# Two-layer trunk: gated recurrence, gated linear attention, grouped attention and MLP

A Trainium2 kernel in Tile, and a series of changes to it. Each change is traced through the code, then its result is given.

The kernel runs two layers over 512 tokens whose 1024 features are held as eight 128-row blocks; the last layer keeps only tokens 256 to 511. Each tile of `weight` comes in by DMA and is split into a high and a low F32R part, and `gemm` sums three products per block in one PSUM tile of `ps_mm`. A layer computes a linear recurrence (`lru_*`), gated linear attention (`gla`, four heads, two directions) and grouped attention, merges the three with gates into `m`, and ends with an output projection and an MLP. Temporaries rotate through the slots of the pools `t2`, `t1`, `g2`, `sm` and the two PSUM pools, and Tile orders the engines by the data each instruction reads and writes. Generators in `tasks` are stepped by `tick()` inside the matrix products, so that modulation work is traced between them.

## The inputs

The reference program's inputs, by name, type and shape:

~~~text
x: float32 [1, 256, 1024]
c: float32 [1, 1024]
ctx: float32 [1, 256, 1024]
c_ctx: float32 [1024]
mod_w: float32 [2, 1024, 6144]
mod_b: float32 [2, 6144]
norm1_g: float32 [2, 1024]
norm2_g: float32 [2, 1024]
w_in: float32 [2, 1024, 9760]
conv_w: float32 [2, 4, 1024]
conv_b: float32 [2, 1024]
lru_a_w: float32 [2, 2, 16, 64, 64]
lru_a_b: float32 [2, 2, 1024]
lru_x_w: float32 [2, 2, 16, 64, 64]
lru_x_b: float32 [2, 2, 1024]
lru_lambda: float32 [2, 2, 1024]
gla_gate_w: float32 [2, 2, 16, 512]
gla_gate_b: float32 [2, 2, 512]
gla_norm_g: float32 [2, 256]
q_norm_g: float32 [2, 128]
k_norm_g: float32 [2, 128]
w_branch: float32 [2, 3, 1024, 1024]
w_out: float32 [2, 1024, 1024]
mlp_w1: float32 [2, 1024, 4096]
mlp_w2: float32 [2, 4096, 1024]
~~~

## The kernel

This version passes the check below. Parts that the changes do not touch are left out, as marked.

~~~python
from contextlib import ExitStack
import concourse.bass as bass
import concourse.tile as tile
from concourse import mybir
from concourse._compat import with_exitstack
F32 = mybir.dt.float32
F32R = mybir.dt.float32r
U32 = mybir.dt.uint32
AF = mybir.ActivationFunctionType
ALU = mybir.AluOpType
PSUM = bass.MemoryType.PSUM
D = 1024
KT = 8
T = 512
EPS = 1e-6
NT2, NT1 = 10, 15
LYS0, LYS1 = (3, 2, 2, 1, 0), (3, 2, 2, 1, 0)
MG = (0, 0, 4, 8, 8), (0, 0, 4, 8, 8)
QORD = "q0mmfq1mmmfummm", "q0mmfq1mmmmmmf"
WSPB, EBB, G2B, WRB = 3, 1, 3, 3
NSPL = 5
WQ = 1
E_KC, E_QC, E_O, E_NEW, E_DEC, E_K, E_V, E_KT, E_PT = "V", "S", "S", "S", "G", "S", "S", "V", "V"
E_LYH, E_LXH, E_LXL = "S", "S", "V"
PMM = 4
NHP = 800
GZP, G0P = 2, 6
AHEAD = 800
L_SM, L_PT = 4.0, 1.5
M_A, M_S = 300, 2.0
NDVE = (0, 2, 5)
NL = 2
O_LX, O_LY, O_GQ, O_GK, O_GV, O_GR, O_GZ = 0, 1024, 2048, 2560, 3072, 4096, 5120
O_AQ, O_AK, O_AV, O_BG = 5152, 6176, 6432, 6688
PCOLS = {}
# ... lines 36 to 40 left out
NPAR = _n
def weight_order(l):
# ... lines 43 to 45 left out
    def head(h):
        return ([("in", O_GK + 128 * h), ("in", O_GQ + 128 * h)]
                + [("tok", O_GV + 256 * h, j) for j in range(4) if h % 2 == 0]
                + [("in", O_GR + 256 * h), ("in", O_GR + 256 * h + 128)])
    def merge(b, i):
        return [("br", b, i), ("in", O_BG + 1024 * b + 128 * i)]
    for h in range(2):
        o += head(h)
# ... lines 54 to 65 left out
    for c in range(5):
        if c < 4:
            o += [("w1", 8 * c + i) for i in range(8)]
        if c > 0:
            o += [("w2", c - 1, i) for i in range(8)]
    return o
class Tokens:
    def __init__(self, t, first):
        self.t, self.first = t, first
    def __getitem__(self, key):
        p, k, s = key
        return self.t[p, k, s.start - self.first:(T if s.stop is None else s.stop) - self.first]
@with_exitstack
def trunk_kernel(ctx: ExitStack, tc: tile.TileContext, out: bass.AP, d: dict):
    nc = tc.nc
    V, S, G, P = nc.vector, nc.scalar, nc.gpsimd, nc.tensor
    const = ctx.enter_context(tc.tile_pool(name="const", bufs=1))
    wraw = ctx.enter_context(tc.tile_pool(name="wraw", bufs=WRB))
    wsp = ctx.enter_context(tc.tile_pool(name="wsp", bufs=WSPB))
    hp = ctx.enter_context(tc.tile_pool(name="hp", bufs=1))
    yp = ctx.enter_context(tc.tile_pool(name="yp", bufs=2))
    bigp = ctx.enter_context(tc.tile_pool(name="bigp", bufs=1))
    lp = ctx.enter_context(tc.tile_pool(name="lp", bufs=1))
    t2 = ctx.enter_context(tc.tile_pool(name="t2", bufs=NT2))
    t1 = ctx.enter_context(tc.tile_pool(name="t1", bufs=NT1))
    g2 = ctx.enter_context(tc.tile_pool(name="g2", bufs=G2B))
    sm = ctx.enter_context(tc.tile_pool(name="sm", bufs=2))
    ps_mm = ctx.enter_context(tc.tile_pool(name="ps_mm", bufs=PMM, space=PSUM))
    ps_mx = ctx.enter_context(tc.tile_pool(name="ps_mx", bufs=8 - PMM, space=PSUM))
    def tmp():
        return t2.tile([128, 512], F32, name="t2")
    def gtmp():
        return g2.tile([128, 512], F32, name="g2")
    def tmp1(dt=F32, shape=(128, 256)):
        return t1.tile(list(shape), dt, name="t1")
    def rsqrt(dst, src, scale, eps):
        n = src.shape[-1]
        V.tensor_scalar(dst, src, scale, eps, op0=ALU.mult, op1=ALU.add)
        G.tensor_tensor(dst, dst, mhalf[:, :n], op=ALU.pow)
    def cp(e):
        return {"V": V.tensor_copy, "S": S.copy, "G": G.tensor_copy}[e]
    def mx():
        return ps_mx.tile([128, 512], F32, name="mx")
    ident = const.tile([128, 128], F32, name="ident")
    masks = const.tile([128, 2, 128], F32, name="masks")
    rmask = const.tile([128, 512], F32, name="rmask")
    par = const.tile([128, NL, NPAR], F32, name="par")
    cs = const.tile([128, KT, 32], F32, name="cs")
    ones = const.tile([128, 128], F32, name="ones")
    meanc = const.tile([128, 1], F32, name="meanc")
    epsc = const.tile([128, 1], F32, name="epsc")
    G.memset(cs, 0.0)
    c8 = const.tile([128, KT, 2], F32, name="c8")
    nc.sync.dma_start(c8, d["cs"])
    nc.sync.dma_start(ident, d["ident"])
    mhalf = const.tile([128, 16], F32, name="mhalf")
# ... lines 122 to 125 left out
    pick = const.tile([128, 2, 32], F32, name="pick")
# ... lines 127 to 129 left out
    def pc(l, name, a=0, n=None):
        lo, hi = PCOLS[name]
        return par[:, l, lo + a:hi if n is None else lo + a + n]
    th = const.tile([128, KT, 2], F32, name="th")
    S.activation(th, c8, AF.Tanh, scale=0.5)
    V.scalar_tensor_tensor(th, th, 1.0, c8, op0=ALU.add, op1=ALU.mult)
    V.tensor_scalar(cs[:, :, 0:2], th, 0.5, None, op0=ALU.mult)
    def load_x():
        x = bigp.tile([128, KT, T], F32, name="big")
        for k in range(0, KT, 2):
            nc.sync.dma_start(x[:, k:k + 2, :], d["xt"][:, k:k + 2, :])
        return x
# ... lines 142 to 144 left out
    def weight(*key, hi=None, lo=None, ahead=AHEAD):
        with tc.high_priority(ahead):
            r = wraw.tile([128, 1024], F32, name="wraw")
            nc.sync.dma_start(r, d["wt"][order[key]])
            wh = wsp.tile([128, 1024], F32R, name="wh")
            wl = wsp.tile([128, 1024], F32R, name="wl")
            if hi == "V":
                V.tensor_copy(wh, r)
            else:
                S.copy(wh, r)
            (G if lo == "G" else V).tensor_tensor(wl, r, wh.bitcast(F32), op=ALU.subtract)
        return wh, wl
    clock = [0.0]
    tasks = []
    busy = [False]
    def mm(o, a, b, **kw):
        clock[0] += b.shape[-1] * (4 if b.dtype == F32 else 1) / 2400
        P.matmul(o, a, b, **kw)
    def tp(o, a):
        clock[0] += a.shape[-1] * 2 / 2400
        P.transpose(o, a, ident)
    def step(t):
        busy[0] = True
        try:
            t[0] = clock[0] + next(t[1])
        except StopIteration:
            tasks.remove(t)
        busy[0] = False
    def tick():
        while not busy[0] and tasks:
            t = min(tasks, key=lambda t: t[0])
            if t[0] > clock[0]:
                break
            step(t)
    def spawn(gen):
        tasks.append([clock[0], gen])
    def finish(done=lambda: not tasks):
        while not done():
            t = min(tasks, key=lambda t: t[0])
            clock[0] = max(clock[0], t[0])
            step(t)
    done = set()
    def need(l, *us):
        finish(lambda: all((l, u) in done for u in us))
    def chain(*gens):
        for g in gens:
            yield from g
    def gemm(w, xh, xl, c0, c1=T):
        wh, wl = (a.rearrange("p (k m) -> p k m", k=8) for a in w)
        n = c1 - c0
        ps = ps_mm.tile([128, 512], F32, name="mm")
        for k in range(KT):
            a, b = xh[:, k, c0:c1], xl[:, k, c0:c1]
            tick()
            mm(ps[:, :n], wh[:, k, :], a, start=k == 0, stop=False)
            mm(ps[:, :n], wh[:, k, :], b, start=False, stop=False)
            mm(ps[:, :n], wl[:, k, :], a, start=False, stop=k == KT - 1)
        return ps[:, :n]
    def gemm_pair(w, xx, high):
        wh, wl = (a.rearrange("p (k m) -> p k m", k=8) for a in w)
        ps = ps_mm.tile([128, 512], F32, name="mm")
        for k in range(KT):
            tick()
            mm(ps, wh[:, k, :], xx(k), start=k == 0, stop=False)
            mm(ps[:, :256], wl[:, k, :], xx(k)[:, high, :], start=False, stop=k == KT - 1)
        return ps
    def gemm_tok(l, c, hh, hl, ts):
        ps = {t: ps_mm.tile([128, 512], F32, name="mm") for t in ts}
        for j in range(4):
            wh, wl = (a.rearrange("p (k m) -> p k m", k=2) for a in weight(l, "tok", c, j))
            for t in ts:
                s = slice(128 * t, 128 * t + 128)
                for i in range(2):
                    k = 2 * j + i
                    tick()
                    mm(ps[t], hh[:, k, s], wh[:, i, :], start=k == 0, stop=False)
                    mm(ps[t], hh[:, k, s], wl[:, i, :], start=False, stop=False)
                    mm(ps[t], hl[:, k, s], wh[:, i, :], start=False, stop=k == KT - 1)
        return ps
    def split_to(hi, lo, src):
        S.copy(hi, src)
        V.tensor_tensor(lo, src, hi.bitcast(F32), op=ALU.subtract)
    modT = [lp.tile([128, 48, 2], F32, name=f"modT{l}") for l in range(NL)]
    def mod_cols(l, n, terms, nk, dsts):
        ps = mx()
        for k in range(nk):
            w, r = terms(k)
            for j in range(4):
                mm(ps[32 * j:32 * j + 32, :n], w, r(n * j), start=k == 0, stop=k == nk - 1)
        sb = tmp1()
        S.copy(sb[:, :n], ps[:, :n])
        yield 0.0
        pt = mx()
# ... lines 238 to 241 left out
        q = 4 // len(dsts)
        for h, o in enumerate(dsts):
            dst = modT[l][:, o:o + q * m, :].rearrange("p (j i) b -> p j i b", j=q)
            bia = pc(l, "modb", o, q * m).rearrange("p (j i) -> p j i", j=q).unsqueeze(3).to_broadcast([128, q, m, 2])
            V.tensor_tensor(dst, src[:, q * h:q * h + q], bia, op=ALU.add)
    def mods(l, us, pace, nd=KT):
        halves = [(u, j) for u in us for j in range(2)]
        def load(u, j, k):
            with tc.high_priority(M_A):
                t = tmp()
                nc.sync.dma_start(t, d["mod_w"][l, u][:, k, 512 * j:512 * j + 512])
            return t
        def turn():
            if last:
                for _ in last[0]:
                    pass
                if last[2]:
                    done.add((l, last[1]))
# ... lines 260 to 285 left out
    def mod_load(l, u, h, tag):
        t = yp.tile([128, KT, 2, 256], F32, name="modw", tag=tag)
        src = d["mod_w"][l, u]
        if u < 2:
            nc.sync.dma_start(t, src.rearrange("p k (h c) -> p k h c", h=2)[:, :, :, 256 * h:256 * h + 256])
        else:
            nc.sync.dma_start(t.rearrange("p k h c -> p k (h c)"), src[:, :, 512 * h:512 * h + 512])
        return t
    def mod_half(l, u, h, t):
        dsts = (4 * u + 2 * h, 8 + 4 * u + 2 * h) if u < 2 else (8 * u + 4 * h, 8 * u + 4 * h + 2)
        for _ in mod_cols(l, 128, lambda k: (cs[:, k, :], lambda c: t[:, k, c // 256, c % 256:c % 256 + 128]), KT,
                          dsts):
            pass
    def norm_stats(x, c0, c1=T):
        n = c1 - c0
        nt = n // 128
        acc = tmp()
        S.activation(acc[:, :n], x[:, 0, c0:c1], AF.Square)
        for k in range(1, KT):
            sq = tmp()
            S.activation(sq[:, :n], x[:, k, c0:c1], AF.Square)
            V.tensor_tensor(acc[:, :n], acc[:, :n], sq[:, :n], op=ALU.add)
# ... lines 308 to 310 left out
        rs = sm.tile([128, 4], F32, name="rs")
        rsqrt(rs[:, :nt], ps[:, :nt], 1.0 / D, EPS)
        pb = mx()
        for t in range(nt):
            dg = tmp1()
            V.tensor_scalar(dg[:, :128], ident, rs[:, t:t + 1], None, op0=ALU.mult)
            P.matmul(pb[:, 128 * t:128 * t + 128], ones, dg[:, :128], start=True, stop=True)
        sb = tmp()
        S.copy(sb[:, :n], pb[:, :n])
        return pb, sb
    def norm_mul(l, which):
        a = sm.tile([128, 8, 2], F32, name="amul")
        g = pc(l, "n1" if which == 1 else "n2").unsqueeze(2).to_broadcast([128, 8, 2])
        h = hp.tile([128, KT, 2, T], F32R, name="h")
        return (h[:, :, 0, :], h[:, :, 1, :], a, g, h)
    def norm_apply(l, which, x, c0, c1, st, hn, ks):
        n = c1 - c0
        sh0, sc0 = (0, 8) if which == 1 else (24, 32)
        hh, hl, a, g = hn[:4]
        k0, k1, s0, s1 = ks[0], ks[-1] + 1, c0 // 256, c1 // 256
        V.scalar_tensor_tensor(a[:, k0:k1, s0:s1], modT[l][:, sc0 + k0:sc0 + k1, s0:s1], 1.0, g[:, k0:k1, s0:s1],
                               op0=ALU.add, op1=ALU.mult)
        for k in ks:
            h = tmp()
            if k % 2:
                G.tensor_tensor(h[:, :n], x[:, k, c0:c1], st[1][:, :n], op=ALU.mult)
            else:
                V.tensor_tensor(h[:, :n], x[:, k, c0:c1], st[0][:, :n], op=ALU.mult)
            for s in range(s0, s1):
                c = slice(256 * s - c0, 256 * s - c0 + 256)
                sc, sh = a[:, k, s:s + 1], modT[l][:, sh0 + k, s:s + 1]
                if k in NDVE:
                    V.tensor_scalar(h[:, c], h[:, c], sc, sh, op0=ALU.mult, op1=ALU.add)
                else:
                    S.activation(h[:, c], h[:, c], AF.Identity, scale=sc, bias=sh)
            split_to(hh[:, k, c0:c1], hl[:, k, c0:c1], h[:, :n])
    hn1 = norm_mul(0, 1)
    mq = [mod_load(0, q // 2, q % 2, ("yh", "yl")[q % 2]) for q in range(WQ)]
    first = [weight(0, "in", O_LY + 128 * i, hi="V", ahead=0) for i in range(2)]
    mq += [mod_load(0, q // 2, q % 2, ("yh", "yl")[q % 2]) for q in range(WQ, 4)]
    st = norm_stats(x1, 0)
# ... lines 352 to 354 left out
    c2 = const.tile([128, NL, 2, 16], F32, name="c2")
    lam = const.tile([128, NL, 16], F32, name="lam")
    la = const.tile([128, NL, 16], F32, name="la")
    lb = const.tile([128, NL, 16], F32, name="lb")
    lc = const.tile([128, NL, 16], F32, name="lc")
# ... lines 360 to 376 left out
    habx = const.tile([128, NL, 32], F32, name="habx")
# ... lines 378 to 380 left out
    for l in range(NL):
# ... lines 382 to 389 left out
        def ytiles(tag):
            if last:
                y = yp.tile([128, KT, T], F32R, name="yp", tag=tag)
                return Tokens(y, 0), Tokens(y, 256)
            return (Tokens(yp.tile([128, KT, T], F32R, name="yh"), 0), Tokens(yp.tile([128, KT, T], F32R, name="yl"), 0))
        y1h, y1l = ytiles("yh")
        ge = {}
        ws_ = [yp.tile([128, 4, 2, T], F32, name="lru", tag=t) for t in ("yh", "yl")]
        ws_.append((yp if last else bigp).tile([128, 4, 2, T], F32, name="lru", tag="yl" if last else "big"))
        def gate_y(i):
            w = first[i] if l == 0 and i < 2 else weight(l, "in", O_LY + 128 * i, hi=E_LYH)
            ps = gemm(w, hh, hl, c0)
            ge[i] = x[:, i, :256] if last else tmp()
            S.activation(ge[i], ps, AF.Gelu_apprx_tanh)
        xcs = {}
        def lru_conv(i):
            ps = gemm(weight(l, "in", O_LX + 128 * i, hi=E_LXH, lo=E_LXL, ahead=AHEAD if l or i > 1 else 0), hh, hl, 0)
            xc = xcs[i] = tmp()
            S.activation(xc, ps, AF.Identity, scale=pc(l, "cw", 8 + i, 1), bias=pc(l, "cb", i, 1))
            x3, p3 = (a.rearrange("p (s t) -> p s t", s=2) for a in (xc, ps))
            for k, (a, b) in ((0, (1, 256)), (2, (0, 255)), (3, (0, 254))):
                V.scalar_tensor_tensor(x3[:, :, a:b], p3[:, :, a + k - 1:b + k - 1], pc(l, "cw", 8 * k + i, 1),
                                       x3[:, :, a:b], op0=ALU.mult, op1=ALU.add)
        def lru_gates(i):
            xc = xcs.pop(i)
            gw = sm.tile([128, 4, 128], F32, name="gw")
# ... lines 416 to 426 left out
        def lru_decay(i):
            rt = ws_[0][:, i % 4]
            for dd in range(2):
                c2m = c2[:, l, 0, 8 * dd + i:8 * dd + i + 1]
                S.activation(rt[:, dd, :], rt[:, dd, :], AF.Exp, scale=c2m, bias=c2m)
        def lru_scan(i):
            rt, tt, ix = (t[:, i % 4] for t in ws_)
            for dd in range(2):
                a, u, h = rt[:, dd, :], tt[:, dd, :], ix[:, dd, :]
                V.scalar_tensor_tensor(u, a, 1.0, u, op0=ALU.add, op1=ALU.mult)
                V.tensor_tensor(u, u, h, op=ALU.mult)
                if dd == 0:
                    V.tensor_tensor_scan(h, a, u, 0.0, op0=ALU.mult, op1=ALU.add)
                else:
                    V.tensor_tensor_scan(h[:, 255::-1], a[:, 255::-1], u[:, 255::-1], 0.0, op0=ALU.mult, op1=ALU.add)
                    V.tensor_tensor_scan(h[:, 511:255:-1], a[:, 511:255:-1], u[:, 511:255:-1], h[:, 0:1],
                                         op0=ALU.mult, op1=ALU.add)
            y = rt[:, 0, c0:]
            V.tensor_tensor(y, ix[:, 0, c0:], ix[:, 1, c0:], op=ALU.add)
            V.tensor_tensor(y, y, ge[i], op=ALU.mult)
            split_to(y1h[:, i, c0:], y1l[:, i, c0:], y)
        def gla_z():
            wz = tmp1(F32, (128, KT, 32))
            nc.sync.dma_start(wz, d["wz"][l])
            wzs = t2.tile([128, KT, 64], F32R, name="wzs", tag="t2")
            split_to(wzs[:, :, :32], wzs[:, :, 32:], wz)
            pz = mx()
            for k in range(KT):
                def hi():
                    P.matmul(pz[:64, :], wzs[:, k, :], hh[:, k, :], start=k == 0, stop=k == KT - 1)
                if k == 0:
                    hi()
                P.matmul(pz[:32, :], wzs[:, k, :32], hl[:, k, :], start=False, stop=False)
                if k:
                    hi()
            zt = tmp()
            zs = t2.tile([128, 512], F32R, name="zs", tag="t2")
            S.copy(zt[:32, :], pz[32:64, :])
            V.tensor_tensor(zt[:32, :], pz[:32, :], zt[:32, :], op=ALU.add)
            S.copy(zs[:32, :], zt[:32, :])
            S.copy(zs[64:96, :], zt[:32, :])
            V.tensor_tensor(zs[32:64, :], zt[:32, :], zs[:32, :].bitcast(F32), op=ALU.subtract)
            return zs
        def c64(t):
            return t.rearrange("p (c t) -> p c t", c=8)
        def gla_gates(h):
            gts = []
            eb = sm.tile([128, 2, 512], F32, name="eb", bufs=EBB)
            gwr = tmp1(F32, (128, 2, 128))
            nc.sync.dma_start(gwr[:96], d["glaw"][l, :, :, 128 * h:128 * h + 128])
            gws = tmp1(F32R, (128, 2, 128))
            S.copy(gws[:96], gwr[:96])
            V.tensor_tensor(gws[64:96], gwr[64:96], gws[64:96].bitcast(F32), op=ALU.subtract)
            for dd in range(2):
                pg = mx()
                P.matmul(pg, gws[:96, dd, :], zs[:96, :], start=True, stop=True)
                bz = pc(l, "gb", 4 * dd + h, 1)
                e, g = eb[:, dd, :], tmp()
                S.activation(e, pg, AF.Abs, bias=bz)
                V.tensor_scalar(g, pg, bz, 0.0, op0=ALU.add, op1=ALU.min)
                gts.append((e, g))
            S.activation(eb, eb, AF.Exp, scale=-1.0)
            S.activation(eb, eb, AF.Ln, bias=1.0)
            bs = []
            for dd, (e, g) in enumerate(gts):
                V.tensor_tensor(g, g, e, op=ALU.subtract)
                if dd == 0:
                    V.tensor_tensor_scan(e, rmask, g, 0.0, op0=ALU.mult, op1=ALU.add)
                else:
                    V.tensor_tensor_scan(e[:, ::-1], rmask, g[:, ::-1], 0.0, op0=ALU.mult, op1=ALU.add)
                bs.append(e)
            return bs
        LYS = LYS0, LYS1
        ly = iter(range(8))
        for j in range(LYS[l][0]):
            gate_y(next(ly))
        lru_conv(0)
        for i in range(0, 8, 2):
            lru_conv(i + 1)
# ... lines 506 to 509 left out
            for j in range(2):
                lru_decay(i + j)
            tt = ws_[1][:, i % 4:i % 4 + 2]
            S.activation(tt, tt, AF.Sqrt, scale=0.25, bias=epsc)
            for j in range(LYS[l][i // 2 + 1]):
                gate_y(next(ly))
            for j in range(2):
                lru_scan(i + j)
            if i == GZP:
                zs = gla_z()
            if i == G0P:
                gates0 = gla_gates(0)
        hg = sm.tile([128, 2], F32, name="hg")
        V.tensor_scalar(hg, pc(l, "gng"), 0.5, None, op0=ALU.mult)
        y2h, y2l = ytiles("yl")
        v2 = {}
        def gla(h):
            bs = gla_gates(h) if h else gates0
            pk = gemm(weight(l, "in", O_GK + 128 * h), hh, hl, 0)
            k_ = tmp()
            cp(E_K)(k_, pk)
            pq = gemm(weight(l, "in", O_GQ + 128 * h), hh, hl, c0)
            q_ = tmp()
            S.activation(q_[:, c0:], pq, AF.Copy, scale=128.0 ** -0.5)
            if h % 2 == 0:
                for t, ps in gemm_tok(l, O_GV + 256 * h, hh, hl, range(4)).items():
                    for a in range(2):
                        v2[h + a, t] = tmp1()
                        cp(E_V)(v2[h + a, t], ps[:, 256 * a:256 * a + 256])
            v_ = [v2.pop((h, t)) for t in range(4)]
            lo = c0 // 64
            nq = 8 - lo
            t0 = c0 // 128
            st = [[None] * 4 for _ in range(2)]
            pts, qhs = [], []
            for dd in range(2):
                b = c64(bs[dd])
                il, im = (63, 31) if dd == 0 else (0, 32)
                f0, f1 = (0, 1) if dd == 0 else (1, 0)
                bl = b[:, :, il:il + 1]
                bm = b[:, lo:, im:im + 1]
                e2, e1 = tmp(), tmp()
                V.tensor_tensor(c64(e2), bl.to_broadcast([128, 8, 64]), b, op=ALU.subtract)
                S.activation(e2, e2, AF.Exp, scale=1.0 / 16)
                S.activation(e1, bs[dd], AF.Exp, scale=1.0 / 16)
                e1p = e1.rearrange("p (t f c) -> p t f c", t=4, f=2)
                dec = sm.tile([128, 4, 2], F32, name="dec")
                cp(E_DEC)(dec, e1p[:, :, :, il])
                e2p = e2.rearrange("p (t f c) -> p t f c", t=4, f=2)
                kp = k_.rearrange("p (t f c) -> p t f c", t=4, f=2)
                qp = q_.rearrange("p (t f c) -> p t f c", t=4, f=2)
                kh = e2
                khp = kh.rearrange("p (t f c) -> p t f c", t=4, f=2)
                V.tensor_tensor(khp, kp, e2p, op=ALU.mult)
                kc = tmp1(F32, (128, 4, 64))
                cp(E_KC)(kc, khp[:, :, f0, :])
                V.tensor_tensor(khp[:, :, f0, :], kc, dec[:, :, f1].unsqueeze(2).to_broadcast([128, 4, 64]),
                                op=ALU.mult)
                decp = sm.tile([128, 4], F32, name="decp")
                V.tensor_tensor(decp, dec[:, :, 0], dec[:, :, 1], op=ALU.mult)
                qh = e1
                qhp = qh.rearrange("p (t f c) -> p t f c", t=4, f=2)
                V.tensor_tensor(qhp[:, t0:], qp[:, t0:], e1p[:, t0:], op=ALU.mult)
                qc = tmp1(F32, (128, 4, 64))
                cp(E_QC)(qc[:, t0:], qhp[:, t0:, f1, :])
                V.tensor_tensor(qhp[:, t0:, f1, :], qc[:, t0:],
                                dec[:, t0:, f0].unsqueeze(2).to_broadcast([128, 4 - t0, 64]), op=ALU.mult)
                qhs.append(qh)
                em, en = tmp(), tmp()
                V.tensor_tensor(c64(em)[:, lo:], b[:, lo:], bm.to_broadcast([128, nq, 64]), op=ALU.subtract)
                S.activation(en[:, c0:], em[:, c0:], AF.Exp, scale=-1.0 / 16)
                S.activation(em[:, c0:], em[:, c0:], AF.Exp, scale=1.0 / 16)
                V.tensor_tensor(em[:, c0:], em[:, c0:], q_[:, c0:], op=ALU.mult)
                V.tensor_tensor(en[:, c0:], en[:, c0:], k_[:, c0:], op=ALU.mult)
                psc = mx()
                for t in range(t0, 4):
                    c = slice(128 * t, 128 * t + 128)
                    P.matmul(psc[:, c], en[:, c], em[:, c], start=True, stop=True)
                for t in range(t0, 4):
                    P.matmul(psc[64 * f0:64 * f0 + 64, 128 * t + 64 * f1:128 * t + 64 * f1 + 64],
                             kc[:, t, :], qc[:, t, :], start=True, stop=True)
                pt = tmp().rearrange("p (t c) -> p t c", t=4)
                G.memset(pt[:, t0:], 0.0)
                V.copy_predicated(pt[:, t0:, :], masks[:, dd:dd + 1, :].to_broadcast([128, 4 - t0, 128]).bitcast(U32),
                                  psc.rearrange("p (t c) -> p t c", t=4)[:, t0:, :])
                pts.append(pt)
                seq = (0, 1, 2, 3) if dd == 0 else (1, 0, 3, 2)
                pkt = mx()
                for t in seq[:3]:
                    P.transpose(pkt[:, 128 * t:128 * t + 128], kh[:, 128 * t:128 * t + 128], ident)
                kt = tmp()
                if dd == 0:
                    cp(E_KT)(kt[:, :384], pkt[:, :384])
                else:
                    S.copy(kt[:, :256], pkt[:, :256])
                    S.copy(kt[:, 384:], pkt[:, 384:])
                cur = None
                for j, t in enumerate(seq):
                    st[dd][t] = cur
                    if j == 3:
                        break
                    pu = mx()
                    P.matmul(pu[:, :256], kt[:, 128 * t:128 * t + 128], v_[t], start=True, stop=True)
                    new = tmp1()
                    if cur is None:
                        cp(E_NEW)(new, pu[:, :256])
                    else:
                        V.scalar_tensor_tensor(new, cur, decp[:, t:t + 1], pu[:, :256], op0=ALU.mult, op1=ALU.add)
                    cur = new
            pt = tmp().rearrange("p (t c) -> p t c", t=4)
            V.tensor_tensor(pt[:, t0:], pts[0][:, t0:], pts[1][:, t0:], op=ALU.add)
            ss = sm.tile([128, 4], F32, name="gss")
            rs = sm.tile([128, 4], F32, name="grs")
            on = [tmp1() for _ in range(4 - t0)]
            for t in range(t0, 4):
                c = slice(128 * t, 128 * t + 128)
                po = mx()
                mm = [(pt[:, t, :], v_[t])]
                mm += [(qhs[dd][:, c], st[dd][t]) for dd in range(2) if st[dd][t] is not None]
                for j, (a, b) in enumerate(mm):
                    P.matmul(po[:, :256], a, b, start=j == 0, stop=j == len(mm) - 1)
                o = on[t - t0]
                S.activation(o, po[:, :256], AF.Square, accum_out=ss[:, t:t + 1])
                cp(E_O)(o, po[:, :256])
            rsqrt(rs[:, t0:], ss[:, t0:], 1.0 / 256, EPS)
            for t in range(t0, 4):
                o = on[t - t0]
                V.tensor_scalar(o, o, rs[:, t:t + 1], None, op0=ALU.mult)
            for j in range(2):
                pr = gemm(weight(l, "in", O_GR + 256 * h + 128 * j), hh, hl, c0)
                y = tmp()
                S.activation(y[:, c0:], pr, AF.Tanh, scale=0.5)
                V.scalar_tensor_tensor(y[:, c0:], y[:, c0:], 1.0, pr, op0=ALU.add, op1=ALU.mult)
                po = mx()
                for t in range(t0, 4):
                    P.transpose(po[:, 128 * t:128 * t + 128], on[t - t0][:, 128 * j:128 * j + 128], ident)
                V.scalar_tensor_tensor(y[:, c0:], po[:, c0:], hg[:, j:j + 1], y[:, c0:],
                                       op0=ALU.mult, op1=ALU.mult)
                split_to(y2h[:, 2 * h + j, c0:], y2l[:, 2 * h + j, c0:], y[:, c0:])
        m = None
        def merge(b, i, yh, yl):
            pb = gemm(weight(l, "br", b, i), yh, yl, c0)
            pg = gemm(weight(l, "in", O_BG + 1024 * b + 128 * i), hh, hl, c0)
            g = gtmp()
            S.activation(g[:, c0:], pg, AF.Tanh, scale=0.5)
            if b == 0:
                V.scalar_tensor_tensor(m[:, i, :], g[:, c0:], 1.0, pb, op0=ALU.add, op1=ALU.mult)
            else:
                V.scalar_tensor_tensor(g[:, c0:], g[:, c0:], 1.0, pb, op0=ALU.add, op1=ALU.mult)
                V.tensor_tensor(m[:, i, :], m[:, i, :], g[:, c0:], op=ALU.add)
            if b == 2:
                split_to(mh[:, i, c0:], ml[:, i, c0:], m[:, i, :])
        m = x[:, :, :256] if last else bigp.tile([128, KT, T], F32, name="big")
        for h in range(4):
            gla(h)
            for i in range(MG[l][h], MG[l][h + 1]):
                merge(0, i, y1h, y1l)
        rt_ = tmp().rearrange("p (a b) -> p a b", a=4)
        nc.sync.dma_start(rt_, d["ropeg"][l])
        cst = tmp().rearrange("p (a b c) -> p a b c", a=2, b=2)
        nc.sync.dma_start(cst, d["ropec"])
        tab = [tmp().rearrange("p (a b c) -> p a b c", a=2, b=2) for _ in range(2)]
        for a in range(2):
            for b in range(2):
                V.tensor_tensor(tab[a][:, b], cst[:, b],
                                rt_[:, 2 * a + b:2 * a + b + 1, :].to_broadcast([128, 2, 128]), op=ALU.mult)
        def rope(dst, src, a, t):
            tw = tmp1()
            s3 = src.rearrange("p (h x) -> p h x", h=2)
            d3 = dst.rearrange("p (h x) -> p h x", h=2)
            s5 = src.rearrange("p (q f x) -> p q f x", q=4, f=2)
            t5 = tw.rearrange("p (q f x) -> p q f x", q=4, f=2)
            sn = tab[a][:, 1, t].rearrange("p (q f x) -> p q f x", q=2, f=2)
            for h in range(2):
                V.tensor_tensor(t5[:, 2 * h:2 * h + 2], s5[:, 2 * h:2 * h + 2, ::-1, :], sn, op=ALU.mult)
            V.tensor_tensor(d3, s3, tab[a][:, 0, t].unsqueeze(1).to_broadcast([128, 2, 128]), op=ALU.mult)
            V.tensor_tensor(dst, dst, tw, op=ALU.add)
        ssk = sm.tile([128, 8], F32, name="ssk")
# ... lines 688 to 697 left out
        rsk = sm.tile([128, 8], F32, name="rsk")
# ... lines 699 to 718 left out
        def gqa_q(j):
            qT = []
            ssq = sm.tile([128, 4, 4 - t0], F32, name="ssq")
# ... lines 722 to 744 left out
            rs = sm.tile([128, 4, 4 - t0], F32, name="rsq")
            rsqrt(rs.rearrange("p a b -> p (a b)"), ssq.rearrange("p a b -> p (a b)"), 1.0, 128.0 * EPS)
            return qT, rs
        def attend(j, gs, qT, rs):
            for g in gs:
                po = mx()
                for t in range(t0, 4):
# ... lines 752 to 755 left out
                    mxs = sm.tile([128, 4], F32, name="mxs", bufs=4)
# ... lines 757 to 765 left out
                    for i in range(nk):
                        tp(pt[:, 128 * i:128 * i + 128], p[:, 128 * i:128 * i + 128])
                    pT = tmp()
                    cp(E_PT)(pT[:, :128 * nk], pt[:, :128 * nk])
                    yield L_PT
                    for i in range(nk):
                        mm(po[:, 128 * t:128 * t + 128], av[i][:, 128 * j:128 * j + 128],
                           pT[:, 128 * i:128 * i + 128], start=i == 0, stop=i == nk - 1)
                split_to(y3h[:, 4 * j + g, c0:], y3l[:, 4 * j + g, c0:], po[:, c0:])
        mi = iter(range(8))
        qs = {}
        for st_ in QORD[l]:
# ... lines 778 to 786 left out
            elif st_ == "u" and l == 0:
                spawn(mods(0, range(2, 6), 2.8, KT - 2))
        if l:
            finish()
        mh, ml = ytiles("yh")
        for i in range(8):
            merge(2, i, y3h, y3l)
        need(l, 2)
        ga = sm.tile([128, 8, 2], F32, name="ga1")
        V.tensor_scalar(ga, modT[l][:, 16:24, :], 0.5, None, op0=ALU.mult)
        if l == 0:
            x = load_x()
        def residual_pair(i, ps, s0):
            for p in (ps[:, :256], ps[:, 256:]):
                V.scalar_tensor_tensor(x[:, i, 256:], p, s0[:, i, 1:2], x[:, i, 256:], op0=ALU.mult, op1=ALU.add)
        def pair(t):
            return lambda k: t.t[:, k, :].rearrange("p (a b) -> p a b", a=2)
        def residual(i, ps, s0, a, b):
            for s in range(a // 256, b // 256):
                c = slice(256 * s, 256 * s + 256)
                V.scalar_tensor_tensor(x[:, i, c], ps[:, 256 * s - a:256 * s - a + 256], s0[:, i, s:s + 1], x[:, i, c],
                                       op0=ALU.mult, op1=ALU.add)
        hn = None
        halves = ((256, 512),) if last else ((0, 256), (256, 512))
        if last:
            mq = [mod_load(l, 5, h, ("yh", "yl")[h]) for h in range(2)]
        for a, b in halves:
            for i in range(8):
                if last:
                    residual_pair(i, gemm_pair(weight(l, "out", i), pair(mh), 1), ga)
                else:
                    residual(i, gemm(weight(l, "out", i), mh, ml, a, b), ga, a, b)
            if hn is None:
                hn = norm_mul(l, 2)
            if last:
                mod_half(l, 5, 0, mq[0])
            with tc.high_priority(NHP):
                st = norm_stats(x, a, b)
            if last:
                mod_half(l, 5, 1, mq[1])
                done.add((l, 5))
            need(l, 3, 4)
            with tc.high_priority(NHP):
                norm_apply(l, 2, x, a, b, st, hn, range(8))
        hh, hl = hn[:2]
        hid = {}
        def up(c, i, a, b):
            uh, ul = hid[c]
            r, r2 = gtmp()[:, :b - a], gtmp()[:, :b - a]
            if last:
                ps = gemm_pair(weight(l, "w1", 8 * c + i), lambda k: hn[4][:, k, :, 256:], 0)
                S.copy(r, ps[:, 256:])
                V.tensor_tensor(r, ps[:, :256], r, op=ALU.add)
                V.scalar_tensor_tensor(r2, r, 0.0, r, op0=ALU.max, op1=ALU.mult)
            else:
                ps = gemm(weight(l, "w1", 8 * c + i), hh, hl, a, b)
                S.activation(r, ps, AF.Relu)
                V.scalar_tensor_tensor(r2, ps, 0.0, r, op0=ALU.max, op1=ALU.mult)
            split_to(uh[:, i, a:b], ul[:, i, a:b], r2)
        def down(c, i, a, b):
            if last:
                residual_pair(i, gemm_pair(weight(l, "w2", c, i), pair(hid[c][0]), 1), modT[l][:, 40:48, :])
            else:
                residual(i, gemm(weight(l, "w2", c, i), *hid[c], a, b), modT[l][:, 40:48, :], a, b)
        for c in range(5):
            if c < 4:
                hid[c] = ytiles(("yh", "yl")[c % 2])
                n = NSPL if c == 0 and not last else 0
                for a, b in halves:
                    for i in range(n):
# ... lines 857 to 859 left out
            if c == 0:
                need(l, 5)
            if c == 4 and not last:
                need(1, 0, 1)
                hn1 = norm_mul(l + 1, 1)
# ... lines 865 to 877 left out
_DIN = ("wt", "mod_w", "xt", "cs", "par", "lruw", "glaw", "wz", "ropeg", "ropec", "ident", "masks", "rmask")
def layout(inp):
    import numpy as np
    f = np.float32
    A = {k: np.asarray(v) for k, v in inp.items()}
    a = {}
    def ktile(w, c, n):
        return w[:, c:c + n].reshape(8, 128, n).transpose(1, 0, 2)
# ... lines 886 to 908 left out
    def put(l, name, v):
        lo, hi = PCOLS[name]
        par[:, l, lo:hi] = v.reshape(hi - lo, 128).T
# ... lines 912 to 954 left out
def kernel(**inputs):
# ... lines 956 to 960 left out
    d = {n: nc.dram_tensor(n, arrays[n].shape, F32, kind="ExternalInput").ap() for n in _DIN}
    out = nc.dram_tensor("out", (128, 8, 256), F32, kind="ExternalOutput").ap()
# ... lines 963 to 968 left out
~~~

## The check

Each version is built for the chip and then run in the instruction-level simulator with its race detector on. The run must end, and the outputs must be finite and agree with the reference within bounds. A version can fail by a data race (a PSUM bank conflict among them), a semaphore race, a deadlock, NaN or inf, wrong values, a read of memory that it has not written, or a refusal by the build. The simulator fills memory that was never written with NaN and refuses most reads of bytes that still belong to an earlier tile. Tile gives a tile its slot at its first write; tiles of one tag take their slots in the order in which the code first writes them, while other ready work may be reordered; a deadlock over slots is found when the kernel is built.

## Change 1, to the kernel above

~~~diff
--- before.py
+++ after.py
@@ -496,6 +496,21 @@
                     V.tensor_tensor_scan(e[:, ::-1], rmask, g[:, ::-1], 0.0, op0=ALU.mult, op1=ALU.add)
                 bs.append(e)
             return bs
+        v2 = {}
+        def gla_proj(h):
+            pk = gemm(weight(l, "in", O_GK + 128 * h), hh, hl, 0)
+            k_ = tmp()
+            cp(E_K)(k_, pk)
+            pq = gemm(weight(l, "in", O_GQ + 128 * h), hh, hl, c0)
+            q_ = tmp()
+            S.activation(q_[:, c0:], pq, AF.Copy, scale=128.0 ** -0.5)
+            if h % 2 == 0:
+                for t, ps in gemm_tok(l, O_GV + 256 * h, hh, hl, range(4)).items():
+                    for a in range(2):
+                        v2[h + a, t] = tmp1()
+                        cp(E_V)(v2[h + a, t], ps[:, 256 * a:256 * a + 256])
+            v_ = [v2.pop((h, t)) for t in range(4)]
+            return k_, q_, v_
         LYS = LYS0, LYS1
         ly = iter(range(8))
         for j in range(LYS[l][0]):
@@ -541,7 +556,7 @@
             nq = 8 - lo
             t0 = c0 // 128
             st = [[None] * 4 for _ in range(2)]
-            pts, qhs = [], []
+            pts, qhs, kts = [], [], []
             for dd in range(2):
                 b = c64(bs[dd])
                 il, im = (63, 31) if dd == 0 else (0, 32)
@@ -597,7 +612,7 @@
                 pkt = mx()
                 for t in seq[:3]:
                     P.transpose(pkt[:, 128 * t:128 * t + 128], kh[:, 128 * t:128 * t + 128], ident)
-                kt = tmp()
+                kt = gtmp()
                 if dd == 0:
                     cp(E_KT)(kt[:, :384], pkt[:, :384])
                 else:
~~~

The change takes `kt` from the `g2` pool through `gtmp()` instead of from `t2`, and adds an uncalled `gla_proj`, an earlier `v2 = {}` and an unused list `kts`. Two things are to be checked: whether the three `g2` slots serve every `kt` and every `g` of `merge` in first-write order, and whether the added names leave the `v2` and weights that `gla` uses unaltered.

`g2` has `G2B = 3` slots of `[128, 512]` F32, the shape `kt` had in `t2`. In code order each direction writes `kt` from `pkt` and reads it in three matmuls into `pu` before the next direction starts. Those matmuls take `mx` slots and the `new` tiles take `t1` slots; none of them needs `g2`. By `MG`, four merges follow head 1 and four follow head 2, and each `g` is read out inside its own merge.

So in code order at most one `g2` tile is live at any point of `gla` or `merge`, and at most two in `up`; the readers that release a slot always stand before the tile that wants it. `t2` only loses tiles. Direction 0 writes columns 0 to 383 and reads blocks 0, 1, 2; direction 1 writes 0 to 255 and 384 to 511 and reads blocks 1, 0, 3, so no unwritten byte is read.

`gla_proj` is called nowhere, so its weights are neither loaded nor multiplied. The second `v2 = {}` still stands before `gla` and rebinds the name before head 0 stores its values. `kts` is never read.

Verdict: it passes the check.

Result: the version passed the check.

## Change 2, to the kernel above

~~~diff
--- before.py
+++ after.py
@@ -200,14 +200,6 @@
             mm(ps[:, :n], wh[:, k, :], b, start=False, stop=False)
             mm(ps[:, :n], wl[:, k, :], a, start=False, stop=k == KT - 1)
         return ps[:, :n]
-    def gemm_pair(w, xx, high):
-        wh, wl = (a.rearrange("p (k m) -> p k m", k=8) for a in w)
-        ps = ps_mm.tile([128, 512], F32, name="mm")
-        for k in range(KT):
-            tick()
-            mm(ps, wh[:, k, :], xx(k), start=k == 0, stop=False)
-            mm(ps[:, :256], wl[:, k, :], xx(k)[:, high, :], start=False, stop=k == KT - 1)
-        return ps
     def gemm_tok(l, c, hh, hl, ts):
         ps = {t: ps_mm.tile([128, 512], F32, name="mm") for t in ts}
         for j in range(4):
@@ -321,12 +313,11 @@
     def norm_mul(l, which):
         a = sm.tile([128, 8, 2], F32, name="amul")
         g = pc(l, "n1" if which == 1 else "n2").unsqueeze(2).to_broadcast([128, 8, 2])
-        h = hp.tile([128, KT, 2, T], F32R, name="h")
-        return (h[:, :, 0, :], h[:, :, 1, :], a, g, h)
+        return (hp.tile([128, KT, T], F32R, name="hh"), hp.tile([128, KT, T], F32R, name="hl"), a, g)
     def norm_apply(l, which, x, c0, c1, st, hn, ks):
         n = c1 - c0
         sh0, sc0 = (0, 8) if which == 1 else (24, 32)
-        hh, hl, a, g = hn[:4]
+        hh, hl, a, g = hn
         k0, k1, s0, s1 = ks[0], ks[-1] + 1, c0 // 256, c1 // 256
         V.scalar_tensor_tensor(a[:, k0:k1, s0:s1], modT[l][:, sc0 + k0:sc0 + k1, s0:s1], 1.0, g[:, k0:k1, s0:s1],
                                op0=ALU.add, op1=ALU.mult)
@@ -496,6 +487,21 @@
                     V.tensor_tensor_scan(e[:, ::-1], rmask, g[:, ::-1], 0.0, op0=ALU.mult, op1=ALU.add)
                 bs.append(e)
             return bs
+        v2 = {}
+        def gla_proj(h):
+            pk = gemm(weight(l, "in", O_GK + 128 * h), hh, hl, 0)
+            k_ = tmp()
+            cp(E_K)(k_, pk)
+            pq = gemm(weight(l, "in", O_GQ + 128 * h), hh, hl, c0)
+            q_ = tmp()
+            S.activation(q_[:, c0:], pq, AF.Copy, scale=128.0 ** -0.5)
+            if h % 2 == 0:
+                for t, ps in gemm_tok(l, O_GV + 256 * h, hh, hl, range(4)).items():
+                    for a in range(2):
+                        v2[h + a, t] = tmp1()
+                        cp(E_V)(v2[h + a, t], ps[:, 256 * a:256 * a + 256])
+            v_ = [v2.pop((h, t)) for t in range(4)]
+            return k_, q_, v_
         LYS = LYS0, LYS1
         ly = iter(range(8))
         for j in range(LYS[l][0]):
@@ -513,35 +519,22 @@
             S.activation(tt, tt, AF.Sqrt, scale=0.25, bias=epsc)
             for j in range(LYS[l][i // 2 + 1]):
                 gate_y(next(ly))
+            if i == G0P:
+                first_head = gla_gates(0), gla_proj(0)
             for j in range(2):
                 lru_scan(i + j)
             if i == GZP:
                 zs = gla_z()
-            if i == G0P:
-                gates0 = gla_gates(0)
         hg = sm.tile([128, 2], F32, name="hg")
         V.tensor_scalar(hg, pc(l, "gng"), 0.5, None, op0=ALU.mult)
         y2h, y2l = ytiles("yl")
-        v2 = {}
         def gla(h):
-            bs = gla_gates(h) if h else gates0
-            pk = gemm(weight(l, "in", O_GK + 128 * h), hh, hl, 0)
-            k_ = tmp()
-            cp(E_K)(k_, pk)
-            pq = gemm(weight(l, "in", O_GQ + 128 * h), hh, hl, c0)
-            q_ = tmp()
-            S.activation(q_[:, c0:], pq, AF.Copy, scale=128.0 ** -0.5)
-            if h % 2 == 0:
-                for t, ps in gemm_tok(l, O_GV + 256 * h, hh, hl, range(4)).items():
-                    for a in range(2):
-                        v2[h + a, t] = tmp1()
-                        cp(E_V)(v2[h + a, t], ps[:, 256 * a:256 * a + 256])
-            v_ = [v2.pop((h, t)) for t in range(4)]
+            bs, (k_, q_, v_) = (gla_gates(h), gla_proj(h)) if h else first_head
             lo = c0 // 64
             nq = 8 - lo
             t0 = c0 // 128
             st = [[None] * 4 for _ in range(2)]
-            pts, qhs = [], []
+            pts, qhs, kts = [], [], []
             for dd in range(2):
                 b = c64(bs[dd])
                 il, im = (63, 31) if dd == 0 else (0, 32)
@@ -597,12 +590,15 @@
                 pkt = mx()
                 for t in seq[:3]:
                     P.transpose(pkt[:, 128 * t:128 * t + 128], kh[:, 128 * t:128 * t + 128], ident)
-                kt = tmp()
+                kt = gtmp()
                 if dd == 0:
                     cp(E_KT)(kt[:, :384], pkt[:, :384])
                 else:
                     S.copy(kt[:, :256], pkt[:, :256])
                     S.copy(kt[:, 384:], pkt[:, 384:])
+                kts.append((kt, decp))
+            for dd, (kt, decp) in enumerate(kts):
+                seq = (0, 1, 2, 3) if dd == 0 else (1, 0, 3, 2)
                 cur = None
                 for j, t in enumerate(seq):
                     st[dd][t] = cur
@@ -812,10 +808,7 @@
             mq = [mod_load(l, 5, h, ("yh", "yl")[h]) for h in range(2)]
         for a, b in halves:
             for i in range(8):
-                if last:
-                    residual_pair(i, gemm_pair(weight(l, "out", i), pair(mh), 1), ga)
-                else:
-                    residual(i, gemm(weight(l, "out", i), mh, ml, a, b), ga, a, b)
+                residual(i, gemm(weight(l, "out", i), mh, ml, a, b), ga, a, b)
             if hn is None:
                 hn = norm_mul(l, 2)
             if last:
@@ -832,22 +825,13 @@
         hid = {}
         def up(c, i, a, b):
             uh, ul = hid[c]
+            ps = gemm(weight(l, "w1", 8 * c + i), hh, hl, a, b)
             r, r2 = gtmp()[:, :b - a], gtmp()[:, :b - a]
-            if last:
-                ps = gemm_pair(weight(l, "w1", 8 * c + i), lambda k: hn[4][:, k, :, 256:], 0)
-                S.copy(r, ps[:, 256:])
-                V.tensor_tensor(r, ps[:, :256], r, op=ALU.add)
-                V.scalar_tensor_tensor(r2, r, 0.0, r, op0=ALU.max, op1=ALU.mult)
-            else:
-                ps = gemm(weight(l, "w1", 8 * c + i), hh, hl, a, b)
-                S.activation(r, ps, AF.Relu)
-                V.scalar_tensor_tensor(r2, ps, 0.0, r, op0=ALU.max, op1=ALU.mult)
+            S.activation(r, ps, AF.Relu)
+            V.scalar_tensor_tensor(r2, ps, 0.0, r, op0=ALU.max, op1=ALU.mult)
             split_to(uh[:, i, a:b], ul[:, i, a:b], r2)
         def down(c, i, a, b):
-            if last:
-                residual_pair(i, gemm_pair(weight(l, "w2", c, i), pair(hid[c][0]), 1), modT[l][:, 40:48, :])
-            else:
-                residual(i, gemm(weight(l, "w2", c, i), *hid[c], a, b), modT[l][:, 40:48, :], a, b)
+            residual(i, gemm(weight(l, "w2", c, i), *hid[c], a, b), modT[l][:, 40:48, :], a, b)
         for c in range(5):
             if c < 4:
                 hid[c] = ytiles(("yh", "yl")[c % 2])
~~~

The change drops `gemm_pair` for `gemm`, splits `h` into `hh` and `hl`, issues head 0's gates and projections before the last `lru_scan` pair, and runs both state recurrences after both `kt` copies. Two things are to be checked: whether `t2` and `t1` can hold `first_head` alongside `ge` and `zs`, and whether both `kt` and `decp` tiles stay valid until their recurrences read them.

`lru_scan` writes only `ws_`, `y1h` and `y1l`, so putting it behind `first_head` keeps the first-write order of `t2` and `t1`. In layer 0, `ge[6]` and `ge[7]` live longer: beside `zs` and two `g`, then beside `zs`, `k_` and `q_`, five of ten slots. In the last layer `ge` lies in `x`. Inside `gla` the largest `t2` set stays nine, as in the kernel above: `zs`, `k_`, `q_`, the first `qh` and `pt`, and the second `e2`, `e1`, `em`, `en`. `t1` peaks at eight value tiles and six `new`, fourteen of fifteen, also unchanged.

`kts` holds two `kt` in three `g2` slots and two `decp` in that name's two `sm` slots. Their readers need `mx` and `t1` slots only, and the second loop rebuilds `seq` for each `dd`.

`norm_mul` returns four items and `norm_apply` unpacks four. `gemm` forms the same three products as `gemm_pair`; with `a, b` of 256 and 512, `Tokens` gives columns 256 to 511 and 0 to 255, and `residual` updates `x[:, i, 256:512]`.

Verdict: it passes the check.

Result: the version passed the check.

## Change 3, on top of change 2

~~~diff
--- before.py
+++ after.py
@@ -13,11 +13,11 @@
 KT = 8
 T = 512
 EPS = 1e-6
-NT2, NT1 = 10, 15
+NT2, NT1 = 13, 15
 LYS0, LYS1 = (3, 2, 2, 1, 0), (3, 2, 2, 1, 0)
 MG = (0, 0, 4, 8, 8), (0, 0, 4, 8, 8)
 QORD = "q0mmfq1mmmfummm", "q0mmfq1mmmmmmf"
-WSPB, EBB, G2B, WRB = 3, 1, 3, 3
+WSPB, EBB, WRB = 3, 1, 3
 NSPL = 5
 WQ = 1
 E_KC, E_QC, E_O, E_NEW, E_DEC, E_K, E_V, E_KT, E_PT = "V", "S", "S", "S", "G", "S", "S", "V", "V"
@@ -88,14 +88,11 @@
     lp = ctx.enter_context(tc.tile_pool(name="lp", bufs=1))
     t2 = ctx.enter_context(tc.tile_pool(name="t2", bufs=NT2))
     t1 = ctx.enter_context(tc.tile_pool(name="t1", bufs=NT1))
-    g2 = ctx.enter_context(tc.tile_pool(name="g2", bufs=G2B))
     sm = ctx.enter_context(tc.tile_pool(name="sm", bufs=2))
     ps_mm = ctx.enter_context(tc.tile_pool(name="ps_mm", bufs=PMM, space=PSUM))
     ps_mx = ctx.enter_context(tc.tile_pool(name="ps_mx", bufs=8 - PMM, space=PSUM))
     def tmp():
         return t2.tile([128, 512], F32, name="t2")
-    def gtmp():
-        return g2.tile([128, 512], F32, name="g2")
     def tmp1(dt=F32, shape=(128, 256)):
         return t1.tile(list(shape), dt, name="t1")
     def rsqrt(dst, src, scale, eps):
@@ -519,17 +516,30 @@
             S.activation(tt, tt, AF.Sqrt, scale=0.25, bias=epsc)
             for j in range(LYS[l][i // 2 + 1]):
                 gate_y(next(ly))
-            if i == G0P:
-                first_head = gla_gates(0), gla_proj(0)
             for j in range(2):
                 lru_scan(i + j)
             if i == GZP:
                 zs = gla_z()
+            if i == G0P:
+                gates0 = gla_gates(0)
         hg = sm.tile([128, 2], F32, name="hg")
         V.tensor_scalar(hg, pc(l, "gng"), 0.5, None, op0=ALU.mult)
         y2h, y2l = ytiles("yl")
+        v2 = {}
         def gla(h):
-            bs, (k_, q_, v_) = (gla_gates(h), gla_proj(h)) if h else first_head
+            bs = gla_gates(h) if h else gates0
+            pk = gemm(weight(l, "in", O_GK + 128 * h), hh, hl, 0)
+            k_ = tmp()
+            cp(E_K)(k_, pk)
+            pq = gemm(weight(l, "in", O_GQ + 128 * h), hh, hl, c0)
+            q_ = tmp()
+            S.activation(q_[:, c0:], pq, AF.Copy, scale=128.0 ** -0.5)
+            if h % 2 == 0:
+                for t, ps in gemm_tok(l, O_GV + 256 * h, hh, hl, range(4)).items():
+                    for a in range(2):
+                        v2[h + a, t] = tmp1()
+                        cp(E_V)(v2[h + a, t], ps[:, 256 * a:256 * a + 256])
+            v_ = [v2.pop((h, t)) for t in range(4)]
             lo = c0 // 64
             nq = 8 - lo
             t0 = c0 // 128
@@ -590,7 +600,7 @@
                 pkt = mx()
                 for t in seq[:3]:
                     P.transpose(pkt[:, 128 * t:128 * t + 128], kh[:, 128 * t:128 * t + 128], ident)
-                kt = gtmp()
+                kt = tmp()
                 if dd == 0:
                     cp(E_KT)(kt[:, :384], pkt[:, :384])
                 else:
@@ -631,11 +641,14 @@
             for t in range(t0, 4):
                 o = on[t - t0]
                 V.tensor_scalar(o, o, rs[:, t:t + 1], None, op0=ALU.mult)
+            ys = []
             for j in range(2):
                 pr = gemm(weight(l, "in", O_GR + 256 * h + 128 * j), hh, hl, c0)
                 y = tmp()
                 S.activation(y[:, c0:], pr, AF.Tanh, scale=0.5)
                 V.scalar_tensor_tensor(y[:, c0:], y[:, c0:], 1.0, pr, op0=ALU.add, op1=ALU.mult)
+                ys.append(y)
+            for j, y in enumerate(ys):
                 po = mx()
                 for t in range(t0, 4):
                     P.transpose(po[:, 128 * t:128 * t + 128], on[t - t0][:, 128 * j:128 * j + 128], ident)
@@ -646,7 +659,7 @@
         def merge(b, i, yh, yl):
             pb = gemm(weight(l, "br", b, i), yh, yl, c0)
             pg = gemm(weight(l, "in", O_BG + 1024 * b + 128 * i), hh, hl, c0)
-            g = gtmp()
+            g = tmp()
             S.activation(g[:, c0:], pg, AF.Tanh, scale=0.5)
             if b == 0:
                 V.scalar_tensor_tensor(m[:, i, :], g[:, c0:], 1.0, pb, op0=ALU.add, op1=ALU.mult)
@@ -792,11 +805,6 @@
         V.tensor_scalar(ga, modT[l][:, 16:24, :], 0.5, None, op0=ALU.mult)
         if l == 0:
             x = load_x()
-        def residual_pair(i, ps, s0):
-            for p in (ps[:, :256], ps[:, 256:]):
-                V.scalar_tensor_tensor(x[:, i, 256:], p, s0[:, i, 1:2], x[:, i, 256:], op0=ALU.mult, op1=ALU.add)
-        def pair(t):
-            return lambda k: t.t[:, k, :].rearrange("p (a b) -> p a b", a=2)
         def residual(i, ps, s0, a, b):
             for s in range(a // 256, b // 256):
                 c = slice(256 * s, 256 * s + 256)
@@ -826,7 +834,7 @@
         def up(c, i, a, b):
             uh, ul = hid[c]
             ps = gemm(weight(l, "w1", 8 * c + i), hh, hl, a, b)
-            r, r2 = gtmp()[:, :b - a], gtmp()[:, :b - a]
+            r, r2 = tmp()[:, :b - a], tmp()[:, :b - a]
             S.activation(r, ps, AF.Relu)
             V.scalar_tensor_tensor(r2, ps, 0.0, r, op0=ALU.max, op1=ALU.mult)
             split_to(uh[:, i, a:b], ul[:, i, a:b], r2)
~~~

The change removes the `g2` pool, raises `NT2` to 13, moves head 0's projections back into `gla`, collects both `y` tiles in `ys`, and deletes `residual_pair` and `pair`. Two things are to be checked: whether 13 `t2` slots cover two deferred `kt` tiles beside everything else live in `gla`, and whether `r`, `r2` and `merge`'s `g` can always get `t2` slots beside the pending tasks' tiles.

A `t2` tile is 2 KiB per partition, so ten `t2` and three `g2` slots took 26 KiB, and thirteen `t2` slots take the same. In `gla` the widest point is the second direction's `en`: `zs`, `k_`, `q_`, the first `qh`, `pt` and `kt`, then `e2`, `e1`, `em` and `en`. That is ten of thirteen. The kernel above has nine live there in ten slots, so the room left for a task's tiles grows from one to three. When the second `kt` is written, `k_`, `q_`, `em` and `en` have had their last readers. The two `y` of `ys` come after both `kt`, `pt` and `qh` are read out.

`merge` has one `g` live, read by one or two vector instructions; `up` has `r` and `r2`, released by the multiplication and by `split_to`. Of these readers only the multiplication writes another `t2` tile, `r2`, the next one in first-write order after `r`; once `r2` has its slot, each slot comes back by itself. They add at most two tiles to what `t2` held before, against three added slots.

`gla` fills and pops its own `v2` again, and `residual_pair` and `pair` have no caller left.

Verdict: it passes the check.

Result: the version passed the check.

## Change 4, to the kernel above

~~~diff
--- before.py
+++ after.py
@@ -541,7 +541,7 @@
             nq = 8 - lo
             t0 = c0 // 128
             st = [[None] * 4 for _ in range(2)]
-            pts, qhs = [], []
+            pts, qhs, kts = [], [], []
             for dd in range(2):
                 b = c64(bs[dd])
                 il, im = (63, 31) if dd == 0 else (0, 32)
@@ -597,12 +597,15 @@
                 pkt = mx()
                 for t in seq[:3]:
                     P.transpose(pkt[:, 128 * t:128 * t + 128], kh[:, 128 * t:128 * t + 128], ident)
-                kt = tmp()
+                kt = gtmp()
                 if dd == 0:
                     cp(E_KT)(kt[:, :384], pkt[:, :384])
                 else:
                     S.copy(kt[:, :256], pkt[:, :256])
                     S.copy(kt[:, 384:], pkt[:, 384:])
+                kts.append((kt, decp))
+            for dd, (kt, decp) in enumerate(kts):
+                seq = (0, 1, 2, 3) if dd == 0 else (1, 0, 3, 2)
                 cur = None
                 for j, t in enumerate(seq):
                     st[dd][t] = cur
~~~

The change takes `kt` from `gtmp()`, stores each direction's `kt` and `decp` in `kts`, and runs both state recurrences in a second loop after the first has finished. Two things are to be checked: whether the `g2` and `sm` slots can hold both directions' `kt` and `decp` until the second loop reads them, and whether `t1` has slots for all `new` tiles beside `v_` and `on`.

In code order the first loop writes `kt` for direction 0 and then for direction 1, and the second loop reads them in that order. Two `kt` are live, and `g2` has `G2B = 3` slots; `g` of `merge` is written only after `gla` returns. `decp` is a name in `sm` with `bufs=2`, so both directions have a slot, and the next head's first `decp` comes after both have been read. The readers are matmuls into `pu` and the update of `new`; they need `mx` and `t1` slots, never a further `g2` or `decp` slot. In `mx`, `psc` and `pkt` of both directions now precede every `pu`; each is evacuated by its own copy, none of which depends on a recurrence.

`t1` holds eight value tiles after an even head's `gemm_tok`. `kc` and `qc` are last read by the matmuls into `psc`, so they are gone before the second loop, which adds three `new` per direction: fourteen of `NT1 = 15`, the same peak that the old order reached. The products for the first `t` read out at least one value tile before its `o` is written, so `on` fits.

Verdict: it passes the check.

Result: the version passed the check.

## Change 5, on top of change 3

~~~diff
--- before.py
+++ after.py
@@ -521,25 +521,12 @@
             if i == GZP:
                 zs = gla_z()
             if i == G0P:
-                gates0 = gla_gates(0)
+                first_head = gla_gates(0), gla_proj(0)
         hg = sm.tile([128, 2], F32, name="hg")
         V.tensor_scalar(hg, pc(l, "gng"), 0.5, None, op0=ALU.mult)
         y2h, y2l = ytiles("yl")
-        v2 = {}
         def gla(h):
-            bs = gla_gates(h) if h else gates0
-            pk = gemm(weight(l, "in", O_GK + 128 * h), hh, hl, 0)
-            k_ = tmp()
-            cp(E_K)(k_, pk)
-            pq = gemm(weight(l, "in", O_GQ + 128 * h), hh, hl, c0)
-            q_ = tmp()
-            S.activation(q_[:, c0:], pq, AF.Copy, scale=128.0 ** -0.5)
-            if h % 2 == 0:
-                for t, ps in gemm_tok(l, O_GV + 256 * h, hh, hl, range(4)).items():
-                    for a in range(2):
-                        v2[h + a, t] = tmp1()
-                        cp(E_V)(v2[h + a, t], ps[:, 256 * a:256 * a + 256])
-            v_ = [v2.pop((h, t)) for t in range(4)]
+            bs, (k_, q_, v_) = (gla_gates(h), gla_proj(h)) if h else first_head
             lo = c0 // 64
             nq = 8 - lo
             t0 = c0 // 128
~~~

The change calls `gla_proj(0)` straight after `gla_gates(0)` at `G0P`, keeps both results in `first_head`, and has `gla` use `gla_proj` for the other heads. Two things are to be checked: whether `t2` and `t1` have slots for `k_`, `q_` and the value tiles at that point, and whether every odd head pops from `v2` the tiles that the preceding even head stored.

At `i == G0P` both `lru_scan` calls stand before `first_head`, so `ge[6]` and `ge[7]` have been read. Between the new and the old place of head 0's projections stand only `hg`, its vector instruction, `ytiles("yl")` and the assignment of `m`, which use `sm`, `yp` and, in layer 0, `bigp`. The first-write order in `t2`, `t1` and the PSUM pools is therefore that of the version it starts from. In `t2` the gates need `zs` and two `g`, and the projections `zs`, `k_` and `q_`, three of thirteen; later, at the second direction's `en`, ten are live. In `t1`, `gwr` and `gws` are read out before the eight value tiles are written, and the peak with six `new` is fourteen of fifteen.

The remaining `v2 = {}` stands before `gla_proj` and is made anew in each layer. `gla_proj(0)` stores `(0, t)` and `(1, t)` for four `t` and pops the first four. Head 1 skips `gemm_tok` and pops the other four; heads 2 and 3 do the same with their keys. `first_head` is `(bs, (k_, q_, v_))`, the shape that `gla` unpacks, and it is used only for `h` equal to 0.

Verdict: it passes the check.

Result: the version passed the check.
